# A change to a kernel

A Trainium2 kernel in raw Bass. Each change is traced through the code before it is run; then its result is given, and at the end why.

## The inputs

From the reference program:

~~~python
D_MODEL = 1024
BATCH = 1
SEQ = 512
DEPTH = 2
DEC_BATCH = 8
DEC_SEQ = 4
PAST_LEN = 4096
PAGE_SIZE = 128
N_EVEN = (DEPTH + 1) // 2
N_ODD = DEPTH // 2
N_VMIX = max(N_ODD - 1, 0)
MIX_A = D_MODEL // 2
H_A = 4
DV_A = MIX_A // H_A
DK_A = DV_A // 2
KA_DIM = H_A * DK_A
GK_RANK = 16
GK_NORM = 16.0
MIX_B = D_MODEL - MIX_A
H_B = 4
DV_B = MIX_B // H_B
N_B = 128
KB_DIM = H_B * N_B
SPLIT_SIZES = (KA_DIM, KA_DIM, MIX_A, MIX_A, GK_RANK, KB_DIM, KB_DIM, MIX_B, MIX_B)
IN_EVEN = sum(SPLIT_SIZES)
CHUNK = 64
LB_FLOOR = 1e-20
N_C = 64
H_C = D_MODEL // N_C
D_DECAY_LORA = 64
D_AAA_LORA = 64
D_MV_LORA = 32
D_GATE_LORA = 128
FFN_DIM = -(-8 * D_MODEL // (3 * 256)) * 256
PLE_DIM = 256
RMS_EPS = 1e-6
GN_EPS = 64e-5
kernel_name = 'gla_hgrn2_rwkv7_hybrid_step'
~~~

The reference program's inputs, by name, type and shape:

~~~text
x_prompt: float32 [1, 512, 1024]
x_sample: float32 [8, 4, 1024]
p_prompt: float32 [2, 1, 512, 256]
p_sample: float32 [2, 8, 4, 256]
state_gla: float32 [1, 8, 4, 64, 128]
state_hgrn: float32 [1, 8, 4, 128, 128]
state_rwkv: float32 [1, 8, 16, 64, 64]
state_shift: float32 [1, 8, 1024]
norm_mix: float32 [2, 1024]
norm_ffn: float32 [2, 1024]
norm_ple: float32 [2, 1024]
norm_final: float32 [1024]
w_in_even: float32 [1, 1024, 3600]
w_gk2: float32 [1, 16, 256]
b_gk: float32 [1, 256]
gla_norm: float32 [1, 128]
hgrn_gamma: float32 [1, 512]
hgrn_norm: float32 [1, 128]
w_out_even: float32 [1, 1024, 1024]
rw_mu: float32 [1, 6, 1024]
rw_wr: float32 [1, 1024, 1024]
rw_wk: float32 [1, 1024, 1024]
rw_wv: float32 [1, 1024, 1024]
rw_wo: float32 [1, 1024, 1024]
rw_w0: float32 [1, 1024]
rw_w1: float32 [1, 1024, 64]
rw_w2: float32 [1, 64, 1024]
rw_a0: float32 [1, 1024]
rw_a1: float32 [1, 1024, 64]
rw_a2: float32 [1, 64, 1024]
rw_v0: float32 [0, 1024]
rw_v1: float32 [0, 1024, 32]
rw_v2: float32 [0, 32, 1024]
rw_g1: float32 [1, 1024, 128]
rw_g2: float32 [1, 128, 1024]
rw_kk: float32 [1, 1024]
rw_ka: float32 [1, 1024]
rw_rk: float32 [1, 16, 64]
rw_lnw: float32 [1, 1024]
rw_lnb: float32 [1, 1024]
w_ffn_gate: float32 [2, 1024, 2816]
w_ffn_up: float32 [2, 1024, 2816]
w_ffn_down: float32 [2, 2816, 1024]
w_ple: float32 [2, 256, 1024]
w_ple_gate: float32 [2, 1024, 1024]
~~~

## The kernel

This version passes the check below. Parts that the changes do not touch are left out, as marked.

~~~python
from contextlib import ExitStack
import numpy as np
import concourse.bass as bass
from concourse import mybir
F32 = mybir.dt.float32
F32R = mybir.dt.float32r
ACT = mybir.ActivationFunctionType
ALU = mybir.AluOpType
ds = bass.ds
P = 128
D = 1024
KT = D // P
TP = 512
NB, ST = 8, 4
TS = NB * ST
T = TP + TS
# ... lines 17 to 28 left out
HC, NC = 16, 64
CO = 32
NCO = T // CO
# ... lines 32 to 35 left out
    def done(self, step):
        self.n += 1
        assert (self.name, step) not in self.seen, (self.name, step)
        self.seen[self.name, step] = self.n
        return self.sem, 1
# ... lines 41 to 44 left out
    def at(self, step):
        if self.known is not None:
            return self.sem, self.known[self.name, step]
        return self.sem, 1
# ... lines 49 to 61 left out
    for level in range(1, LEVELS + 1):
# ... lines 63 to 74 left out
    for level in range(1, 6):
# ... lines 76 to 85 left out
def trunk(nc, a, o, known, seen, stop=99):
    ctx = ExitStack()
    with ctx:
# ... lines 89 to 92 left out
        class Section:
            def __init__(self, name):
                def signal(by):
                    return Signal(sem(f"{name}_{by}"), f"{name}_{by}", seen, known)
# ... lines 97 to 100 left out
        xs = sb("x_split", [P, 2 * KT * T], F32R)
# ... lines 102 to 112 left out
        MIXC = 30016
        mix_byte = (nc.sbuf_base + 31) // 32 * 32
        mix = sb("mix", [P, MIXC])
        ps = ctx.enter_context(nc.psum_tensor("ps", [P, 8, 512], F32))
# ... lines 117 to 123 left out
        bank_free = [sem("banksA_read"), sem("banksB_read")]
# ... lines 125 to 133 left out
        X = (xh, xl)
# ... lines 135 to 163 left out
        used = {}
# ... lines 165 to 170 left out
        def each(eng, n, name, body, first=0):
# ... lines 172 to 214 left out
        def unit_products(pe, name, i, s, ready=None, freed=False):
# ... lines 216 to 219 left out
            pe.wait_ge(bank_free[s], use)
# ... lines 221 to 231 left out
        def pe_stage(pe, name, ready=None, freed=False):
# ... lines 233 to 236 left out
            first = 0
            if ready is not None:
                for s in range(len(units)):
                    unit_products(pe, name, 0, s, ready if s == 0 else None, freed and n == 1)
                first = 1
# ... lines 242 to 270 left out
        nrm = cols(38 * T, 2, T)
# ... lines 272 to 292 left out
        def act_embed(act):
            act.dma_start(ident[:, :], a["ident"][:, 0:P]).then_inc(x_in, 16)
            act.dma_start(xtok[:, 0:4, :], a["x_prompt"][0].rearrange("(a p) d -> p a d", p=P)).then_inc(x_in, 16)
            act.dma_start(xtok[0:TS, 4, :], a["x_sample"].rearrange("b t d -> (b t) d")).then_inc(x_in, 16)
# ... lines 297 to 378 left out
        def scaled(eng, signal, n, k):
# ... lines 380 to 383 left out
            if k >= 3:
                eng.wait_ge(*n.s.dve.at(f"l{k - 3}"))
            eng.tensor_tensor(n.y[:, k % 3, :], hT[:, k, :], n.rs, ALU.mult).then_inc(*signal.done(f"y{k}"))
# ... lines 387 to 438 left out
        def pe_even_in(pe):
# ... lines 440 to 442 left out
            for s in range(2):
                pe.wait_ge(bank_free[s], used["gk"][s])
            for j, (tt, half) in enumerate((t, k) for t in range(5) for k in range(2)):
                n = P if tt < 4 else TS
                if j >= 4:
                    pe.wait_ge(*E1.dve.at(f"vt{j - 4}"))
# ... lines 449 to 451 left out
                mm.then_inc(*E1.pe.done(f"vt{j}"))
            pe.wait_ge(bank_free[0], used["f_b"][0])
# ... lines 454 to 462 left out
        def act_even_in(act):
            act.dma_start(wgk2[0:16, :], a["w_gk2"][0]).then_inc(*E1.dma.loaded("wgk2"))
            decay = act_decay(act)
            for name, fn in (("v_a", None), ("i_b", None), ("gk", "gk"), ("f_b", None), ("k_a", None), ("q_a", None),
                             ("q_b", "q"), ("g_a", "g"), ("g_b", "g")):
                n, units = stages[name]
                for i in range(n):
                    for s in range(len(units)):
# ... lines 471 to 473 left out
                        if fn == "gk":
                            act.activation(two(lrT)[0:16], out2(s)[0:16], ACT.Copy).then_inc(bank_free[s], 1)
                        if fn == "q":
                            act.activation(two(qq[:, 2 + 2 * i + s, :]), out2(s), ACT.Silu).then_inc(bank_free[s], 1)
                        if fn == "g":
                            t = 2 * i + s + (4 if name == "g_b" else 0)
                            act.activation(two(gate[:, t, :]), out2(s), ACT.Silu).then_inc(bank_free[s], 1)
                        if fn == "g" or (name, i, s) == ("q_b", 1, 1):
                            next(decay, None)
        def dve_even_in(dve):
            decay = dve_decay(dve)
            for name, fn in (("v_a", 0), ("i_b", 4), ("gk", None), ("f_b", "f"), ("k_a", "k"), ("q_a", "qa"),
                             ("q_b", None), ("g_a", None), ("g_b", None)):
                n, units = stages[name]
                for i in range(n):
                    for s in range(len(units)):
# ... lines 490 to 492 left out
                        if fn in (0, 4):
                            t = fn + 2 * i + s
                            dve.tensor_copy(two(vT[:, t, :]), out2(s)).then_inc(bank_free[s], 1)
                        if fn == "f":
                            dve.tensor_copy(two(lg[:, 2 + 2 * i + s, :]), out2(s)).then_inc(bank_free[s], 1)
                        if fn == "k":
                            dve.tensor_copy(two(kk[:, s, :]), out2(s)).then_inc(bank_free[s], 1)
# ... lines 500 to 505 left out
                if name == "gk":
                    for j, (tt, half) in enumerate((t, k) for t in range(5) for k in range(2)):
                        nt = P if tt < 4 else TS
                        dve.wait_ge(*E1.pe.at(f"vt{j}"))
# ... lines 510 to 519 left out
        def dve_decay(dve):
# ... lines 521 to 530 left out
            dve.wait_ge(bank_free[0], used["k_a"][0])
            dve.wait_ge(bank_free[1], used["k_a"][1])
# ... lines 533 to 559 left out
            dve.wait_ge(*E2.act.at("kb"))
# ... lines 561 to 564 left out
            dve.wait_ge(bank_free[0], used["g_a"][0])
            dve.wait_ge(bank_free[1], used["g_a"][1])
# ... lines 567 to 573 left out
        def act_decay(act):
# ... lines 575 to 585 left out
            act.activation(kk[:, 2:6, :], kk[:, 2:6, :], ACT.Exp).then_inc(*E2.act.done("kb"))
# ... lines 587 to 619 left out
        def dve_scores(dve):
# ... lines 621 to 623 left out
            def factors(n):
                kt, level = steps[n]
# ... lines 626 to 632 left out
            def masked(j):
# ... lines 634 to 658 left out
                dve.tensor_tensor(mt[0:TS, 1, 0:96].rearrange("p (l t) -> p l t", l=3),
                                  ps[0:TS, b0 + 3, 256:352].rearrange("p (l t) -> p l t", l=3),
                                  lvmask[0:TS, 0:3, 0:TS], ALU.mult).then_inc(*E3.dve.done(f"s{h}"))
                dve.wait_ge(*E3.dve.at(f"s{h}"))
                dve.tensor_tensor(mt[0:TS, 1, 0:32], mt[0:TS, 1, 0:32], mt[0:TS, 1, 32:64], ALU.add).then_inc(
                    *E3.dve.done(f"s2{h}"))
                dve.wait_ge(*E3.dve.at(f"s2{h}"))
                dve.tensor_tensor(pT[0:TS, h, 4, 0:TS], mt[0:TS, 1, 0:32], mt[0:TS, 1, 64:96], ALU.add).then_inc(
                    *E3.dve.done(f"ps{h}"))
            done = 0
            for n in range(len(steps)):
                if n >= 1:
                    factors(n - 1)
                kt, level = steps[n]
# ... lines 673 to 697 left out
        def pe_scores(pe):
            for s in range(2):
                pe.wait_ge(bank_free[s], used["w_out"][s])
            pe.wait_ge(*E2.dve.at("qb"))
            pe.wait_ge(*E2.dve.at("kb3"))
            for j, (kt, h) in enumerate(jobs):
# ... lines 704 to 707 left out
                for level in range(LEVELS + 1):
                    left = kk[r0:r0 + dk, kt, :] if level == 0 else qk[r0:r0 + dk, level - 1, :]
                    right = qq[r0:r0 + dk, kt, :] if level == 0 else left
                    if level:
                        pe.wait_ge(*E3.dve.at(f"qk{steps.index((kt, level))}"))
# ... lines 713 to 724 left out
        def pe_chunks(pe):
            for j in range(KTILES):
# ... lines 727 to 734 left out
                pe.transpose(ps[0:TS, b0 + 1, 0:P], kk[:, j, TP:T], ident[:, :]).then_inc(*E4.pe.done(f"kt{j}"))
            pe.wait_ge(*E4.act.at(f"kt{KTILES - 1}"))
            pe.wait_ge(*E3.dve.at(f"qh{KTILES - 1}"))
            for c in range(NCE):
# ... lines 739 to 752 left out
                if c > 0:
                    even, odd = [0, 2], [1, 3]
                    for i, h in enumerate((even if r == 0 else odd) + [4, 5, 6, 7] + (odd if r == 0 else even)):
# ... lines 756 to 759 left out
                        mm = pe.matmul(ps[:, b0, h * CE:(h + 1) * CE], state[c % 2][r0:r0 + dk, kt, :],
                                       qq[r0:r0 + dk, kt, c * CE:(c + 1) * CE], start=False, stop=True,
                                       skip_group_check=True)
# ... lines 763 to 767 left out
            for kt in range(KTILES):
# ... lines 769 to 780 left out
                for h in heads_of[kt]:
# ... lines 782 to 786 left out
                    for b in range(NB):
                        mm = pe.matmul(ps[:, 3, h * TS + b * ST:h * TS + (b + 1) * ST], sst[kt][r0:r0 + dk, b, :],
                                       qq[r0:r0 + dk, kt, TP + b * ST:TP + (b + 1) * ST], start=False, stop=True,
                                       skip_group_check=True)
                    mm.then_inc(*E4.pe.done(f"so{h}"))
        def act_chunks(act):
            for j in range(KTILES):
# ... lines 794 to 799 left out
                act.activation(ktok[0:TS, 4, j * P:(j + 1) * P], ps[0:TS, b0 + 1, 0:P], ACT.Copy).then_inc(
# ... lines 801 to 813 left out
            act.activation(oT[:, :, TP:T], ps[:, 3, 0:8 * TS].rearrange("p (h t) -> p h t", h=8), ACT.Copy).then_inc(
# ... lines 815 to 839 left out
        def pool_chunks(pool):
# ... lines 841 to 846 left out
            def load(kt):
                parts = sample_state(("state_gla", "state_hgrn"), kt)
# ... lines 849 to 866 left out
        def masked_values(pool, h):
            if h >= 2:
                pool.wait_ge(*E4.pe.at(f"vx{h - 2}"))
            pool.tensor_tensor(vx[0:TS, h % 2, :, :],
                               vtok[0:TS, 4, h * DV:(h + 1) * DV].unsqueeze(1).to_broadcast([TS, NB, DV]),
                               batE[0:TS, :].unsqueeze(2).to_broadcast([TS, NB, DV]), ALU.mult).then_inc(
# ... lines 873 to 896 left out
        def head(act, h):
            act.wait_ge(*E5.dve.at(f"y{h}"))
            act.activation(xh[:, h, :], nrm[:, h % 2, :], ACT.Copy).then_inc(*E5.act.done(f"h{h}"))
# ... lines 900 to 927 left out
        def add_stage(name, ready, norm=None):
# ... lines 929 to 931 left out
            def act_part(act):
                def body(i, last):
                    for s in range(2):
                        act.wait_ge(mm_ok[s], used[name][s] + i + 1)
                        ahead(act_head, act, name, s, i, last)
                        if norm is not None:
                            act.wait_ge(bank_free[s], used[name][s] + i + 1)
                            square(act, norm, s, 2 * i + s)
                each(act, n, name, body)
            def dve_part(dve):
                if norm is not None:
                    clear_sum(dve, norm)
                def body(i, last):
                    for s in range(2):
                        dve.wait_ge(mm_ok[s], used[name][s] + i + 1)
                        h = hT[:, ds(2 * i + s, 1), :].rearrange("p one (h t) -> p (one h) t", h=2)
                        dve.tensor_tensor(h, h, out2(s), ALU.add).then_inc(bank_free[s], 1)
# ... lines 949 to 975 left out
        def tail_of(i):
# ... lines 977 to 981 left out
            def act_in(act):
# ... lines 983 to 987 left out
                act.dma_start(ptok[0:TS, 4, :], a["p_sample"][i].rearrange("b t d -> (b t) d")).then_inc(
# ... lines 989 to 1019 left out
            def up(half):
# ... lines 1021 to 1024 left out
                def act_part(act):
                    def body(j, last):
# ... lines 1027 to 1029 left out
                        act.activation(two(act_out), out2(0), ACT.Silu).then_inc(bank_free[0], 1)
                        act.wait_ge(bank_free[0], used[name][0] + j + 1)
# ... lines 1032 to 1037 left out
                def dve_part(dve):
                    def body(j, last):
                        ahead(dve_rest, dve, name, 0, j, last)
                        dve.wait_ge(bank_free[0], used[name][0] + j + 1)
# ... lines 1042 to 1045 left out
                        dve.sem_inc(bank_free[1], 1)
# ... lines 1047 to 1074 left out
            def act_ple(act):
                for j, it, s in tiles:
# ... lines 1077 to 1080 left out
                    act.activation(two(sig_out[:, s, :]), out2(s), ACT.Sigmoid).then_inc(bank_free[s], 1)
# ... lines 1082 to 1086 left out
            def dve_ple(dve):
                clear_sum(dve, norm_n)
                for j, it, s in tiles:
# ... lines 1090 to 1092 left out
                    dve.wait_ge(bank_free[s], used[name][s] + it + 1)
# ... lines 1094 to 1122 left out
        def pool_final(pool):
# ... lines 1124 to 1127 left out
            pool.dma_start(o["y_sample"].rearrange("b t d -> (b t) d"), ytok[0:TS, 4, :]).then_inc(out_sem, 16)
# ... lines 1129 to 1133 left out
        O1 = Section("odd_proj")
        O2 = Section("odd_quads")
        O3 = Section("odd_gate")
        kbF = mix[:, 0:8704].rearrange("p (i s t) -> p i s t", i=KT, s=2)
        qrF = mix[:, 8704:17408].rearrange("p (i s t) -> p i s t", i=KT, s=2)
        kb = mix[:, 0:8704].rearrange("p (i n s t) -> p i n s t", i=KT, n=NCO, s=2)
# ... lines 1140 to 1144 left out
        SC0 = 26112
# ... lines 1146 to 1160 left out
        quad = nc.alloc_sbuf_tensor_at("odd_quad", [P, 8704], F32, offset=xs_byte)
        vu = quad[:, 0:2048].rearrange("p (c g i v) -> p c g i v", c=2, g=2, i=KT)
        sc = quad[:, 4096:6144].rearrange("p (c g i t) -> p c g i t", c=2, g=2, i=KT)
        aT, xT, xx, bT, pp = (quad[:, 6144 + 512 * i:6144 + 512 * (i + 1)] for i in range(5))
        resetO = tab[:, 0:T]
        s16 = tab[0:HC, 0:T]
# ... lines 1167 to 1181 left out
        def act_mix2(act):
            act.wait_ge(*O0.pe.at(f"mix{KT - 1}"))
            act.activation(lw_.rearrange("p (h t) -> p h t", h=2), ps[0:64, 4:6, 0:TH], ACT.Tanh).then_inc(
                *O0.act.done("lw"))
            act.wait_ge(*O0.pe.at(f"mix{2 * KT - 1}"))
# ... lines 1187 to 1198 left out
        def dve_mix(dve):
# ... lines 1200 to 1206 left out
            for k in range(KT):
                x4 = xn[:, k, TP:T].rearrange("p (b t) -> p b t", t=ST)
# ... lines 1209 to 1217 left out
            for m, name in ((1, "lw"), (4, "la")):
                for k in range(KT):
                    j = (0 if m == 1 else KT) + k
                    if j >= 2:
                        dve.wait_ge(*O0.pe.at(f"mix{j - 2}"))
# ... lines 1223 to 1227 left out
            for i in range(KT):
# ... lines 1229 to 1232 left out
                dve.tensor_tensor_scan(qrF[:, i, 1, :], resetO, t, 0.0, ALU.mult, ALU.add).then_inc(
# ... lines 1234 to 1238 left out
        def pe_mix(pe):
            pe.wait_ge(*O0.dma.at("all"))
            pe.wait_ge(*norm_o.s.act.at("ln"))
            for m, w in enumerate((w1, a1)):
                for k in range(KT):
                    j = m * KT + k
                    pe.wait_ge(*O0.dve.at(f"mix{j}"))
# ... lines 1246 to 1248 left out
                    mm.then_inc(*O0.pe.done(f"mix{j}"))
            for s in range(2):
                pe.wait_ge(bank_free[s], used["rw_r"][s])
# ... lines 1252 to 1272 left out
        def mixed(dve, name, k):
# ... lines 1274 to 1277 left out
            else:
                dve.wait_ge(*O0.pe.at(f"mix{2 * KT - 1}"))
# ... lines 1280 to 1312 left out
        def plain(eng_split, name):
            def run(eng):
                for i, s, t, last in units_of(name):
                    eng.wait_ge(mm_ok[s], used[name][s] + i + 1)
# ... lines 1317 to 1324 left out
        def act_r(act):
            for i, s, t, last in units_of("rw_r"):
# ... lines 1327 to 1330 left out
                act.activation(two(kbF[:, t, 1, :]), out2(s), ACT.Copy).then_inc(bank_free[s], 1)
        def act_k(act):
            for i, s, t, last in units_of("rw_k"):
# ... lines 1334 to 1346 left out
                act.activation(e2, qrF[:, t, 1, :], ACT.Exp, scale=-1.0).then_inc(*O1.act.done(f"e2{t}"))
                act.activation(qrF[:, t, 1, :], qrF[:, t, 1, :], ACT.Exp)
                act.activation(qrF[:, t, 0, :], qrF[:, t, 0, :], ACT.Exp).then_inc(*O1.act.done(f"e{t}"))
                act.wait_ge(*O1.dve.at(f"be{t}"))
                act.activation(kb[:, t, :, 0, :], chunked(t2), ACT.Copy).then_inc(*O1.act.done(f"k0{t}"))
        def act_v(act):
            for i, s, t, last in units_of("rw_v"):
                act.wait_ge(mm_ok[s], used["rw_v"][s] + i + 1)
                ahead(act_head, act, "rw_v", s, i, last)
                if t == 1:
                    act.wait_ge(*O1.dve.at("n16"))
# ... lines 1358 to 1363 stand in the diff
                if t == 0:
                    pe.wait_ge(*O0.act.at(f"a{KT - 1}"))
                else:
                    k_sums(pe, t - 1)
# ... lines 1368 to 1383 stand in the diff
            if t == 0:
                pe.wait_ge(*O1.act.at("rs"))
                pe.wait_ge(*O1.dma.at("spread"))
            if t >= 3:
                pe.wait_ge(*O1.dve.at(f"nm{t - 3}"))
            pe.matmul(ps[:, 4 + t % 3, :], spread_n[:, t * P:(t + 1) * P], n16[:, 0:TP], start=True, stop=True).then_inc(
                *O1.pe.done(f"sp{t}"))
        def pool_spread(pool):
            pool.wait_ge(*O1.dve.at(f"end{KT - 1}"))
            pool.wait_ge(*O1.act.at(f"k0{KT - 1}"))
            pool.dma_start(spread_n, a["head_spread"]).then_inc(*O1.dma.loaded("spread"))
# ... lines 1395 to 1406 left out
        def dve_k(dve):
            for i, s, t, last in units_of("rw_k"):
# ... lines 1409 to 1423 left out
                dve.sem_inc(bank_free[s], 1)
# ... lines 1425 to 1439 left out
                dve.tensor_tensor(qrF[:, t, 0, :], t1, qrF[:, t, 0, :], ALU.mult)
                dve.wait_ge(*O1.dve.at(f"be{t}"))
                dve.tensor_tensor(kb[:, t, :, 1, :], chunked(t1), chunked(e2), ALU.mult).then_inc(*O1.dve.done(f"end{t}"))
            dve.wait_ge(*O1.pe.at(f"s{KT - 1}"))
            dve.tensor_scalar(two(n16), ps[0:HC, 4:6, 0:TH], 1e-24, None, ALU.max).then_inc(*O1.dve.done("n16"))
            dve.tensor_copy(two(s16), ps[0:HC, 6:8, 0:TH]).then_inc(*O1.dve.done("s16"))
        def act_g1(act):
            for i, s, t, last in units_of("rw_g1"):
                act.wait_ge(mm_ok[s], used["rw_g1"][s] + i + 1)
                ahead(act_head, act, "rw_g1", s, i, last)
                act.activation(two(gs), out2(s), ACT.Sigmoid).then_inc(bank_free[s], 1)
        def dve_v(dve):
            for i, s, t, last in units_of("rw_v"):
                dve.wait_ge(mm_ok[s], used["rw_v"][s] + i + 1)
                ahead(dve_rest, dve, "rw_v", s, i, last)
# ... lines 1455 to 1468 stand in the diff
            factors = ps[:, 4 + t % 3, :].rearrange("p (n t) -> p n t", t=CO)
            dve.tensor_tensor(kb[:, t, 0:NCO - 1, 1, :], kb[:, t, 0:NCO - 1, 1, :], factors, ALU.mult).then_inc(
                *O1.dve.done(f"nm{t}"))
        odd_parts = [
            dict(scalar=act_mix),
            norm_part(norm_o),
            dict(tensor=pe_mix, scalar=act_mix2, vector=dve_mix, gpsimd=pool_shift),
            dict(tensor=lambda e: pe_stage(e, "rw_r", x_ready("rw_r"), freed=True),
                 scalar=lambda e: (act_x(e, "rw_r"), act_r(e)), vector=lambda e: (dve_x(e, "rw_r"), dve_r(e))),
            dict(tensor=pe_k, scalar=act_k, vector=dve_k),
            dict(scalar=act_v, vector=dve_v, gpsimd=pool_spread),
        ]
        QUADS = TP // P
        slot_in = [sem("state_in_even"), sem("state_in_odd")]
        slot_out = [sem("state_out_even"), sem("state_out_odd")]
        id32 = mix[:, SC0 + 3072:SC0 + 3072 + CO]
        g2, spread = mix[:, 21760:21760 + D], mix[0:HC, 21760 + D:21760 + 2 * D]
        heads2 = [(g, i) for i in range(KT) for g in range(2)]
        def quad_shape(q):
            return (list(range(4)), P, 2, P) if q < QUADS else ([0], 64, 1, TS)
        def spots(q):
            js, _, ncp, _ = quad_shape(q)
            return [(2 * par + g, cp, g, i) for cp in range(ncp) for i in range(KT) for par in range(min(2, len(js)))
                    for g in range(2)]
        def level_count(q):
            return 5 if q < QUADS else 2
        def blocks(ap, q):
            js, pr, ncp, _ = quad_shape(q)
            return ap[0:pr, 0:256 * ncp].rearrange("p (c t) -> p c t", t=CO)
# ... lines 1498 to 1506 stand in the diff
        def key_rows(q, cp, i, g):
            return kb_by_token[:, i, 4 * q + 2 * cp + g, :] if q < QUADS else kb_sample[:, i, g, :]
# ... lines 1509 to 1527 stand in the diff
        def taken(by, q, kind, x):
# ... lines 1529 to 1539 stand in the diff
                if kind == "sc":
                    cp, g = x
                    for i in range(KT):
                        for par in range(min(2, len(js))):
                            n = 4 * q + 2 * cp + par
                            mm = pe.matmul(out[64 * par:64 * par + 64, i * 64:(i + 1) * 64],
# ... lines 1546 to 1551 stand in the diff
                    n = 4 * q + 2 * (x // 2)
                    for i in range(4):
                        mm = pe.transpose(out[0:pr, i * P:(i + 1) * P], kb[:, 4 * (x % 2) + i, n:n + (pr // 64), :, :],
                                          ident[:, :])
                elif kind == "P":
                    pe.wait_ge(*O2.dve.at(f"b{q}{x}"))
                    for tile, cp, g, i in spots(q):
                        mm = pe.matmul(at_block(out, tile, cp, i), at_block(bT, tile, cp, i), at_block(xx, tile, cp, i),
                                       start=True, stop=True)
                elif kind == "X":
                    pe.wait_ge(*O2.act.at(f"P{q}{x}"))
                    for tile, cp, g, i in spots(q):
                        mm = pe.matmul(at_block(out, tile, cp, i), at_block(pp, tile, cp, i),
                                       at_block(xTs[q % 2], tile, cp, i), start=True, stop=True)
                elif kind == "st":
# ... lines 1567 to 1570 left out
                else:
                    pe.wait_ge(*O2.act.at("st6"))
                    pe.wait_ge(*O2.dve.at("st7"))
                    for b in range(NB):
                        for i in range(KT):
                            for g in range(2):
                                r = slice(64 * g, 64 * g + 64)
                                o2 = out[r, i * 64:(i + 1) * 64].rearrange("p (s t) -> p s t", s=2)
                                mm = pe.matmul(o2[:, :, b * ST:(b + 1) * ST], hs[r, i, b, :],
                                               qr[r, i, NCO - 1, :, b * ST:(b + 1) * ST], start=True, stop=True)
                mm.then_inc(*O2.pe.done(part_name(q, kind, x)))
                read_by[bank] = lambda by=by, q=q, kind=kind, x=x: taken(by, q, kind, x)
# ... lines 1583 to 1588 stand in the diff
                    act.wait_ge(*O2.pe.at(name))
                    if kind == "vt":
                        for j in js:
                            act.activation(
                                vus[q % 2][64 * (j % 2):64 * (j % 2) + 32, j // 2, :, 0:4, :].rearrange("p g i v -> p i g v"),
                                ps[32 * j:32 * j + 32, bank, :].rearrange("p (i g v) -> p i g v", i=4, g=2),
                                ACT.Copy).then_inc(*O2.act.done(name if j == js[-1] else f"vt{q}_{j}"))
                    elif kind == "kt":
                        half = slice(4 * (x % 2), 4 * (x % 2) + 4)
                        n = 4 * q + 2 * (x // 2)
                        dst = kb_by_token[0:pr, half, n:n + 2, :] if q < QUADS else kb_sample[0:pr, half, :, :]
                        act.activation(dst, ps[0:pr, bank, :].rearrange("p (i g c) -> p i g c", i=4, g=2),
                                       ACT.Copy).then_inc(*O2.act.done(name))
                    elif kind == "P":
                        act.activation(pp[0:pr, 0:256 * ncp], ps[0:pr, bank, 0:256 * ncp], ACT.Copy).then_inc(
                            *O2.act.done(name))
                    else:
                        act.activation(hs[:, :, x, :], ps[:, bank, :].rearrange("p (i v) -> p i v", i=KT),
                                       ACT.Copy).then_inc(*O2.act.done(name))
# ... lines 1608 to 1613 stand in the diff
                return lvO[0:pr, level - 1, :].unsqueeze(1).to_broadcast([pr, nb, CO])
            if q == 0:
                for k in range(4):
                    r = slice(32 * k, 32 * k + 32)
                    mm = dve.tensor_copy(id32[r, :], ident[r, r])
                mm.then_inc(*O2.dve.done("id32"))
                dve.wait_ge(*O2.dve.at("id32"))
            for kind, x, by, bank in parts_of(q):
                if by == "dve":
                    name = part_name(q, kind, x)
                    dve.wait_ge(*O2.pe.at(name))
                    if kind == "sc":
                        dve.tensor_tensor(scs[q % 2][0:pr, x[0], x[1], :, :],
                                          ps[0:pr, bank, :].rearrange("p (i t) -> p i t", i=KT),
                                          scm[0:pr, q // QUADS, :].unsqueeze(1).to_broadcast([pr, KT, 64]),
                                          ALU.mult).then_inc(*O2.dve.done(name))
                        if x == (ncp - 1, 1):
# ... lines 1631 to 1637 left out
                            mm.then_inc(*O2.dve.done(f"aT{q}"))
                            dve.wait_ge(*O2.dve.at(f"aT{q}"))
                            dve.tensor_tensor(blocks(bT, q), blocks(aT, q), halving(1), ALU.mult).then_inc(
                                *O2.dve.done(f"b{q}1"))
                            dve.wait_ge(*O2.dve.at(f"b{q}1"))
                            dve.tensor_tensor(blocks(xTq, q), id32[0:pr].unsqueeze(1).to_broadcast([pr, nb, CO]),
                                              blocks(bT, q), ALU.subtract).then_inc(*O2.dve.done(f"X{q}1"))
                            next_level(dve, q, 2)
                    elif kind == "vt":
                        for j in js:
                            dve.tensor_copy(
                                vus[q % 2][64 * (j % 2):64 * (j % 2) + 32, j // 2, :, 4:8, :].rearrange("p g i v -> p i g v"),
                                ps[32 * j:32 * j + 32, bank, :].rearrange("p (i g v) -> p i g v", i=4, g=2)).then_inc(
                                *O2.dve.done(name if j == js[-1] else f"vt{q}_{j}"))
                    elif kind == "X":
                        dve.tensor_tensor(xTq[0:pr, 0:32 * nb], xTq[0:pr, 0:32 * nb], ps[0:pr, bank, 0:32 * nb],
                                          ALU.subtract).then_inc(*O2.dve.done(name))
                        if x < level_count(q):
                            next_level(dve, q, x + 1)
                    elif kind == "st":
                        dve.tensor_copy(hs[:, :, x, :], ps[:, bank, :].rearrange("p (i v) -> p i v", i=KT)).then_inc(
                            *O2.dve.done(name))
                    else:
                        dve.tensor_copy(rts, ps[:, bank, :].rearrange("p (i s t) -> p i s t", i=KT, s=2)).then_inc(
                            *O2.dve.done(name))
# ... lines 1663 to 1668 stand in the diff
                              lvO[0:pr, level - 1, :].unsqueeze(1).to_broadcast([pr, 8 * ncp, CO]), ALU.mult).then_inc(
                *O2.dve.done(f"b{q}{level}"))
        def go_on(preparation, n):
            for _ in range(n):
                next(preparation, None)
        def pe_chunk(pe, q, j, preparation):
            n, cp, par = 4 * q + j, j // 2, j % 2
            vu, sc, xT = vus[q % 2], scs[q % 2], xTs[q % 2]
            if j == 0:
                pe.wait_ge(*O2.act.at(f"kt{q}{2 * quad_shape(q)[2] - 1}"))
                pe.wait_ge(*O2.dve.at(f"X{q}{level_count(q)}"))
                pe.wait_ge(*O2.dve.at(f"vt{q}1"))
            rb, sample = 64 * par, q == QUADS
            for i in range(KT):
                for g in range(2):
                    mm = pe.matmul(ps[rb + 32 * g:rb + 32 * g + 32, 2 + g, i * NC:(i + 1) * NC],
                                   sc[rb:rb + 32, cp, g, i, 0:CO], vu[rb:rb + 32, cp, g, i, :],
                                   start=i == 0, stop=False, skip_group_check=True)
# ... lines 1687 to 1727 left out
            for i in range(KT):
                for g in range(2):
                    mm = pe.matmul(ps[64 * g:64 * g + 64, 6, i * CO:(i + 1) * CO], vu[r, cp, g, i, :],
                                   sc[r, cp, g, i, CO:2 * CO], start=n == 0 and i == 0, stop=True,
                                   skip_group_check=True)
            mm.then_inc(*O2.pe.done(f"o{n}"))
            go_on(preparation, 2)
        def act_chunks_odd(act, q, preparation):
            vu = vus[q % 2]
# ... lines 1737 to 1751 left out
        def dve_chunks_odd(dve, q, preparation):
            vu = vus[q % 2]
# ... lines 1754 to 1777 left out
        def pool_states(pool):
            pool.wait_ge(*O1.pe.at("sps"))
            pool.wait_ge(*O1.dve.at("s16"))
# ... lines 1781 to 1805 left out
        def dve_new_states(dve):
            dve.wait_ge(*O2.act.at(f"U{4 * QUADS}"))
            dve.wait_ge(*O2.dve.at(f"U{4 * QUADS}"))
# ... lines 1809 to 1829 left out
        def state_rows(eng, signal, b):
            half = 0 if signal is O2.act else 1
            eng.wait_ge(*O2.pe.at(f"so{b}"))
            if b >= 2:
                eng.wait_ge(slot_out[b % 2], 16 * (b // 2))
            elif half == 0:
                eng.wait_ge(*O2.pe.at(f"st{NB - 2 + b}"))
            dst = lio[64 * (b % 2):64 * (b % 2) + 64, half * 512:half * 512 + 512]
            src = ps[0:64, 2 + 2 * (b % 2) + half, :]
            if half == 0:
                eng.activation(dst, src, ACT.Copy).then_inc(*signal.done(f"so{b}"))
# ... lines 1841 to 1847 stand in the diff
                pool.wait_ge(*O2.act.at(f"so{b}"))
                pool.wait_ge(*O2.dve.at(f"so{b}"))
                dst = o["rwkv_sample"][0, b] if b < NB else o["rwkv_prompt"][0, 0]
                pool.dma_start(dst.rearrange("h v k -> v h k"),
                               lio[64 * (b % 2):64 * (b % 2) + 64, :].rearrange("p (h k) -> p h k", h=HC)).then_inc(
# ... lines 1853 to 1858 left out
        def act_ogate(act):
            act.wait_ge(*O2.pe.at(f"so{NB}"))
            act.wait_ge(*O2.act.at(f"o{4 * QUADS}"))
            def outputs(i):
                if i >= 2:
                    act.wait_ge(*O3.dve.at(f"xc{i - 2}"))
                act.activation(ot[:, i % 2, :], qrF[:, i, 0, :], ACT.Copy).then_inc(*O3.act.done(f"o{i}"))
            outputs(0)
            act.wait_ge(*O3.dma.at("all"))
            act.wait_ge(*O1.dve.at("s16"))
# ... lines 1869 to 1969 left out
            if k == 0:
                pe.wait_ge(*O3.dve.at(f"y{KT - 1}"))
            pe.wait_ge(*O3.dve.at(f"l{k}"))
        out_odd = add_stage("rw_o", o_ready, norm_f1)
        def states_out(eng):
# ... lines 1975 to 1982 stand in the diff
                go_on(preparation, len(parts_of(QUADS - 1)))
# ... lines 1984 to 1992 stand in the diff
            dict(tensor=pe_ogate, scalar=act_ogate, vector=dve_ogate),
            dict(tensor=out_odd[0], scalar=lambda e: (out_odd[1](e), states_out(e)), vector=out_odd[2]),
        ]
        OUTS = 2 + 5
        tail_parts = [tail_of(0), tail_of(1)]
        todo = [
            dict(sync=lambda e: [sp_stage(e, n) for n in order[:order.index("rw_r")]]),
            dict(vector=first_counts),
            dict(tensor=pe_embed, scalar=act_embed, vector=dve_embed),
            dict(scalar=lambda e: [act_head(e, "v_a", s, 0) for s in range(2)],
                 vector=lambda e: [dve_rest(e, "v_a", s, 0) for s in range(2)]),
            norm_part(norm0),
            dict(tensor=pe_even_in, scalar=act_even_in, vector=dve_even_in),
            dict(tensor=pe_scores, scalar=act_scores, vector=dve_scores, gpsimd=pool_scores),
            dict(tensor=pe_chunks, scalar=act_chunks, vector=dve_chunks, gpsimd=pool_chunks),
            dict(tensor=pe_gate, scalar=act_gate, vector=dve_gate),
            dict(tensor=out_even[0], scalar=out_even[1], vector=out_even[2]),
            dict(scalar=act_hgrn_out),
# ... lines 2011 to 2074 left out
~~~

## The check

Each version is built for the chip and then run in the instruction-level simulator with its race detector on. The run must end, and the outputs must be finite and agree with the reference within bounds. A version can fail by a data race, a semaphore race, a deadlock, NaN or inf, wrong values, a read of memory that it has not written, or a refusal by the build. The simulator fills memory that was never written with NaN and refuses most reads of bytes that still belong to an earlier tile.

## Change 1, to the kernel above

~~~diff
--- before.py
+++ after.py
@@ -1358,6 +1358,9 @@
                     act.activation(n16, n16, ACT.Ln, scale=float(2.0 ** 17)).then_inc(*O1.act.done("ln"))
                     act.wait_ge(*O1.act.at("ln"))
                     act.activation(n16, n16, ACT.Exp, scale=-0.5, bias=bias17[0:HC]).then_inc(*O1.act.done("rs"))
+                if t == 0:
+                    early["act"] = act_prepare(act, 0)
+                go_on(early["act"], parts_after.get(t, 0))
         def pe_k(pe):
             for i, s, t, last in units_of("rw_k"):
                 unit_products(pe, "rw_k", i, s, x_ready("rw_k") if t == 0 else None, t == KT - 1)
@@ -1368,16 +1371,20 @@
             pe_stage(pe, "rw_g1", x_ready("rw_g1"), freed=True)
             unit_products(pe, "rw_v", 0, 0, x_ready("rw_v"))
             k_sums(pe, KT - 1)
+            early["pe"] = pe_prepare(pe, 0)
             for i, s, t, last in units_of("rw_v")[1:]:
                 unit_products(pe, "rw_v", i, s)
-                if t >= 2:
-                    spread_norm(pe, t - 2)
-            for t in range(KT - 2, KT):
-                spread_norm(pe, t)
-            for t in range(KT):
-                mm = pe.matmul(ps[:, 7, t * TS:(t + 1) * TS], spread_n[:, t * P:(t + 1) * P], n16[:, TP:T],
-                               start=t == 0, stop=t == KT - 1, skip_group_check=True)
-            mm.then_inc(*O1.pe.done("sps"))
+                for tile in spread_after.get(t, ()):
+                    spread_norm(pe, tile)
+                if t == 4:
+                    for tile in range(KT):
+                        mm = pe.matmul(ps[:, 7, tile * TS:(tile + 1) * TS], spread_n[:, tile * P:(tile + 1) * P],
+                                       n16[:, TP:T], start=tile == 0, stop=tile == KT - 1, skip_group_check=True)
+                    mm.then_inc(*O1.pe.done("sps"))
+                go_on(early["pe"], parts_after.get(t, 0))
+        early = {}
+        spread_after = {2: (0, 1, 2), 3: (3, 4, 5), 4: (6, 7)}
+        parts_after = {5: 2, 6: 2, 7: 1}
         n16 = e1[0:HC, :]
         spread_n = mix[0:HC, SC0 + 2 * T:SC0 + 2 * T + D]
         def spread_norm(pe, t):
@@ -1455,14 +1462,17 @@
                 if t == 0:
                     dve.wait_ge(*O1.dve.at(f"rw_vl{KT - 1}"))
                 dve.tensor_copy(two(vF[:, t, :]), out2(s)).then_inc(bank_free[s], 1)
-                if t >= 2:
-                    normed(dve, t - 2)
-            for t in range(KT - 2, KT):
-                normed(dve, t)
-            dve.wait_ge(*O1.pe.at("sps"))
-            tails = ps[:, 7, 0:KT * TS].rearrange("p (i t) -> p i t", i=KT)
-            dve.tensor_tensor(qrF[:, :, 0, TP:T], qrF[:, :, 0, TP:T], tails, ALU.mult)
-            dve.tensor_tensor(kb[:, :, NCO - 1, 1, :], kb[:, :, NCO - 1, 1, :], tails, ALU.mult).then_inc(*O1.dve.done("nrm"))
+                if t == 0:
+                    early["dve"] = dve_prepare(dve, 0)
+                for tile in spread_after.get(t, ()):
+                    normed(dve, tile)
+                if t == 4:
+                    dve.wait_ge(*O1.pe.at("sps"))
+                    tails = ps[:, 7, 0:KT * TS].rearrange("p (i t) -> p i t", i=KT)
+                    dve.tensor_tensor(qrF[:, :, 0, TP:T], qrF[:, :, 0, TP:T], tails, ALU.mult)
+                    dve.tensor_tensor(kb[:, :, NCO - 1, 1, :], kb[:, :, NCO - 1, 1, :], tails, ALU.mult).then_inc(
+                        *O1.dve.done("nrm"))
+                go_on(early["dve"], parts_after.get(t, 0))
         def normed(dve, t):
             dve.wait_ge(*O1.pe.at(f"sp{t}"))
             dve.tensor_tensor(qrF[:, t, 0, 0:TP], qrF[:, t, 0, 0:TP], ps[:, 4 + t % 3, :], ALU.mult)
@@ -1498,9 +1508,13 @@
         def at_block(ap, tile, cp, i):
             c = (cp * KT + i) * CO
             return ap[32 * tile:32 * tile + 32, c:c + CO]
-        vus = [vu, mix[:, 21760:23808].rearrange("p (c g i v) -> p c g i v", c=2, g=2, i=KT)]
-        scs = [sc, quad[:, 2048:4096].rearrange("p (c g i t) -> p c g i t", c=2, g=2, i=KT)]
-        xTs = [xT, mix[:, 23808:24320]]
+        vus = [vu, quad[:, 2048:4096].rearrange("p (c g i v) -> p c g i v", c=2, g=2, i=KT)]
+        scs = [mix[:, 21760:23808].rearrange("p (c g i t) -> p c g i t", c=2, g=2, i=KT), sc]
+        xTs = [mix[:, 23808:24320], xT]
+        def scratch(q):
+            if q > 0:
+                return aT, xx, bT, pp
+            return mix[:, 24320:24832], mix[:, 24832:25344], mix[:, 25344:25856], mix[:, SC0:SC0 + 512]
         kb_by_token = mix[:, 0:8704].rearrange("p (i n c) -> p i n c", i=KT, n=NCO)
         kb_sample = mix[:, 24320:25344].rearrange("p (i g c) -> p i g c", i=KT, g=2)
         read_by = {}
@@ -1509,19 +1523,25 @@
         def parts_of(q):
             ncp = quad_shape(q)[2]
             parts = [("sc", (cp, g), "dve") for cp in range(ncp) for g in range(2)]
-            parts += [("vt", 0, "act"), ("vt", 1, "dve")]
-            keys = [("kt", j, "act") for j in range(2 * ncp)]
-            for level in range(2, level_count(q) + 1):
-                parts.append(("P", level, "act"))
-                parts += keys[0:1]
-                parts.append(("X", level, "dve"))
-                parts += keys[1:2]
-                keys = keys[2:]
+            vt = [("vt", 0, "act"), ("vt", 1, "dve")]
+            kt = [("kt", j, "act") for j in range(2 * ncp)]
+            levels = [[("P", level, "act"), ("X", level, "dve")] for level in range(2, level_count(q) + 1)]
+            if q == 0:
+                parts += levels[0] + vt
+                for j, pair in enumerate(levels[1:]):
+                    parts += [pair[0], kt[j], pair[1]]
+                parts += kt[len(levels) - 1:]
+            elif q < QUADS:
+                (p2, x2), (p3, x3), (p4, x4), (p5, x5) = levels
+                parts += vt + [p2, kt[0], x2, kt[1], p3, kt[2], x3, kt[3], p4, x4, None, p5, None, x5]
+            else:
+                parts += vt + [levels[0][0], kt[0], levels[0][1], kt[1]]
             if q >= 3:
                 parts += [("st", b, "dve" if b % 2 else "act") for b in range(4 * q - 12, 4 * q - 8)]
             if q == QUADS:
                 parts.append(("rts", 0, "dve"))
-            return [(kind, x, by, k % 2) for k, (kind, x, by) in enumerate(parts)]
+            first = 6 if q == 0 else 0
+            return [(*part, first + k % 2) if part else (None, 0, None, 0) for k, part in enumerate(parts)]
         def part_name(q, kind, x):
             return {"sc": lambda: f"sc{q}{x[0]}{x[1]}", "st": lambda: f"st{x}", "rts": lambda: "rts"}.get(
                 kind, lambda: f"{kind}{q}{x}")()
@@ -1529,11 +1549,14 @@
             return (O2.act if by == "act" else O2.dve).at(part_name(q, kind, x))
         def pe_prepare(pe, q):
             js, pr, ncp, nt = quad_shape(q)
+            aT, xx, bT, pp = scratch(q)
             if q == 0:
-                for s in range(2):
-                    pe.wait_ge(bank_free[s], used["rw_o"][s])
                 pe.wait_ge(*O1.dve.at("nrm"))
+                pe.wait_ge(*O1.dve.at("s16"))
             for kind, x, by, bank in parts_of(q):
+                if kind is None:
+                    yield
+                    continue
                 if bank in read_by:
                     pe.wait_ge(*read_by[bank]())
                 out = ps[:, bank, :]
@@ -1546,6 +1569,9 @@
                                            kb[64 * g:64 * g + 64, i, n, :, :], qr[64 * g:64 * g + 64, i, n, :, :],
                                            start=True, stop=True)
                 elif kind == "vt":
+                    if q == 0:
+                        for s in range(2):
+                            pe.wait_ge(bank_free[s], used["rw_o"][s])
                     for i in range(4):
                         mm = pe.transpose(out[0:nt, i * P:(i + 1) * P], vF[:, 4 * x + i, q * P:q * P + nt], ident[:, :])
                 elif kind == "kt":
@@ -1583,6 +1609,7 @@
                 yield
         def act_prepare(act, q):
             js, pr, ncp, nt = quad_shape(q)
+            aT, xx, bT, pp = scratch(q)
             for kind, x, by, bank in parts_of(q):
                 if by == "act":
                     name = part_name(q, kind, x)
@@ -1608,6 +1635,7 @@
                 yield
         def dve_prepare(dve, q):
             js, pr, ncp, nt = quad_shape(q)
+            aT, xx, bT, pp = scratch(q)
             nb = 8 * ncp
             xTq = xTs[q % 2]
             def halving(level):
@@ -1663,6 +1691,7 @@
                 yield
         def next_level(dve, q, level):
             _, pr, ncp, _ = quad_shape(q)
+            aT, xx, bT, pp = scratch(q)
             dve.wait_ge(*O2.dve.at(f"X{q}{level - 1}"))
             dve.transpose(xx[0:pr, 0:256 * ncp], xTs[q % 2][0:pr, 0:256 * ncp])
             dve.tensor_tensor(blocks(bT, q), blocks(aT, q),
@@ -1841,7 +1870,7 @@
             else:
                 eng.tensor_copy(dst, src).then_inc(*signal.done(f"so{b}"))
         def pool_out(pool):
-            pool.wait_ge(*O2.pe.at(f"o{4 * QUADS - 1}"))
+            pool.wait_ge(*O2.pe.at(f"o{4 * QUADS}"))
             pool.dma_start(g2, a["rw_g2"][0]).then_inc(*O3.dma.loaded("g2"))
             pool.dma_start(spread, a["head_spread"]).then_inc(*O3.dma.loaded("all"))
             for b in range(NB + 1):
@@ -1975,8 +2004,8 @@
             eng.wait_ge(slot_out[0], 16 * (NB // 2 + 1))
             eng.wait_ge(slot_out[1], 16 * (NB // 2))
         odd_late = [dict(gpsimd=pool_states)]
-        def all_quads(eng, prepare, chunks):
-            go_on(prepare(eng, 0), len(parts_of(0)))
+        def all_quads(eng, name, prepare, chunks):
+            go_on(early[name], len(parts_of(0)))
             for q in range(QUADS + 1):
                 preparation = prepare(eng, q + 1) if q < QUADS else iter(())
                 chunks(eng, q, preparation)
@@ -1984,9 +2013,9 @@
         def pe_chunks_odd(pe, q, preparation):
             for j in quad_shape(q)[0]:
                 pe_chunk(pe, q, j, preparation)
-        odd_late += [dict(tensor=lambda e: all_quads(e, pe_prepare, pe_chunks_odd),
-                          scalar=lambda e: all_quads(e, act_prepare, act_chunks_odd),
-                          vector=lambda e: all_quads(e, dve_prepare, dve_chunks_odd))]
+        odd_late += [dict(tensor=lambda e: all_quads(e, "pe", pe_prepare, pe_chunks_odd),
+                          scalar=lambda e: all_quads(e, "act", act_prepare, act_chunks_odd),
+                          vector=lambda e: all_quads(e, "dve", dve_prepare, dve_chunks_odd))]
         odd_late += [
             dict(tensor=pe_new_states, scalar=lambda e: [state_rows(e, O2.act, b) for b in range(NB + 1)],
                  vector=dve_new_states, gpsimd=pool_out),
~~~

### Trace

1. Hunks in order.
 - `act_v`: creates `early["act"]` at t=0, then advances it by `parts_after`.
 - `pe_k`/rw_v: `spread_norm` is regrouped (`spread_after`: t=2, 3, 4), "sps" moves to t=4 (bank 7), and quad-0 parts follow units 5, 6, 7.
 - `dve_v`: the same regrouping for `normed` and "nrm".
 - `vus`, `scs`, `xTs` swap places, and `scratch(q)` puts quad 0's aT, xx, bT, pp in `mix`.
 - `parts_of`: new order, `None` parts, and banks 6/7 for q=0.
 - `pe_prepare`: waits "nrm" and "s16" first; the rw_o `bank_free` waits move to "vt".
 - `scratch` unpacked in four functions.
 - `pool_out`: waits o16 instead of o15.
 - `all_quads`: resumes the early generators.

2. Regrouped norms: can they deadlock? PE after unit 2 issues sp0..2. sp0 waits "rs" (ACT at t=1, fed by n16) and the spread DMA. DVE at t=2 runs `normed` 0..2, giving nm0..2. PE after unit 3 issues sp3..5, waiting nm0..2; DVE at t=3 gives nm3..5. PE after unit 4 issues sp6 and sp7, waiting nm3 and nm4, then "sps". DVE at t=4 waits sp6, sp7, sps and gives "nrm". Every wait points to an earlier issue, so there is no cycle.

3. sp2 now comes after unit 2 instead of unit 4 and writes bank 4+2=6. Does it race with `dve.tensor_copy(two(s16), ps[0:HC, 6:8, 0:TH])`? sp2 waits no nm. Unit 2 is (i=1, s=0), and `unit_products` waits `bank_free[0]` to reach its use count. That count takes in the increment of vF t=0's copy, which DVE issues after s16. The Trainium skill states strict FIFO for VectorE, so the copy's completion follows s16's read. Banks 4 and 5 are covered by n16 → rs, and bank 7 ("sps") by nm0, which DVE also issues after s16. This closes.

4. Early parts, q=0. The list is sc00, sc01, sc10, sc11, P2, X2, vt0, vt1, P3, kt0, X3, P4, kt1, X4, P5, kt2, X5, kt3: 18 parts. `parts_after = {5: 2, 6: 2, 7: 1}` runs five of them early.
 - t=5: PE waits nrm (DVE issued it at t=4), then sc00 in bank 6 and sc01 in 7. DVE writes id32 and reads both.
 - t=6: sc10 waits sc00's reader and sc11 waits sc01's. DVE then forms aT, b01, X01 and calls `next_level(dve, q, 2)`, which signals b02.
 - t=7: PE P2 waits b02 and sc10's reader; ACT copies P2.
 Each `go_on` follows that unit's matmul or copy, and DVE's `ahead` for the coming weights stands before its `go_on`. No cycle.

5. Are banks 6/7 free then? The last spread reader of bank 6 is `normed(5)` and that of bank 7 is the tails multiplication, both no later than "nrm". rw_v's `out2(s)` pairs lie in banks 0-3, since the spread products hold 4-6 and "sps" holds 7. Later, `pe_chunk` writes bank 6 in chunk 0 only after its waits on X05 (k=16, bank 6) and kt03 (k=17, bank 7), the last users of both. Quad 1 goes back to banks 0/1 with no `read_by` entry there. PE has by then waited `bank_free[s], used["rw_o"][s]` in vt of q=0, so rw_v's readers are done.

6. Are kb and qr complete for sc? The normed multiplications finish at "nrm". Slot 0 of kb (`k0{t}`) is ordered through `pool_spread`, which waits `k0{KT - 1}` before the DMA that sp0 waits for. Among these parts vF is read only in vt, after the rw_o counts. Closed.

7. Does an early write hit `xs`, still read by units 6 and 7? `odd_quad` stands at `xs_byte`, 8704 words, exactly the size of `xs`. Quad 0's early destinations are scs[0] = mix 21760:23808, xTs[0] = 23808:24320, aT 24320:24832, xx 24832:25344, bT 25344:25856, and pp 26112:26624. None is in `quad`. vus[0] is in `quad`, but vt carries the rw_o waits, which imply that all rw_v products finished. Quad 1's `quad` writes follow that on PE.

8. Who holds the `mix` words before? vF ends at 17408+4352=21760 on its size, so the early destinations lie behind it. spread_n is 27200:28224, clear of pp. n16's address is left out, but its last read is "sps", before nrm and so before any prepare write. id32 at 29184 is written on DVE after the "sps" wait. The tenants of 25344:25856 and SC0:SC0+512 (possibly `gs` or `lio`) are in left-out lines; nothing printed shows an overlap. `pool_states` now starts earlier, after "sps" at t=4; its destination is left out too.

9. Later reuse: kb_sample 24320:25344 is written in quad 4's kt, far after quad 0's scratch was read, and PE order carries that. xTs[0] stops at 24320, so it does not touch kb_sample. g2 and spread fill 21760:23808, now scs[0], whose last user is quad 4 (even). `pool.wait_ge(*O2.pe.at(f"o{4 * QUADS}"))` is o16, after chunk 16's last `sc` product. Quad 4 needs no g2, so no cycle arises.

10. Shapes and names: `vus[1]` is quad 2048:4096 = 2·2·8·64, and scs has the same size. `scratch` slices are [128,512] float32, as before. aT, xx, bT, pp are unpacked in pe_prepare, act_prepare, dve_prepare and next_level; pe_chunk takes only vu, sc and xT. `early` is filled in act_v, pe_k and dve_v, which stand before `all_quads` in each stream.

11. Quads 1 to 3: k = 14 P4 (bank 0), 15 X4 (1), 16 None, 17 P5 (1), 18 None, 19 X5 (1). P5 waits X4's reader; X5 waits `O2.act` P5. `None` yields on PE, and ACT and DVE match no engine and yield too, so the three generators stay in step. Was a tight neighbour added? Formerly P4, X4, P5, X5 were adjacent; now only P4 and X4 are. Quad 3 has 24 parts with st, and the drain uses `len(parts_of(QUADS - 1))` = 24. Quad 4 has 2+2+4+4+1=13. All parts run.

12. kt order: q=0's kt overwrites kb rows for n 0..3 only after every sc product of q=0, by PE order and ACT's wait on the kt transpose. chunk 0 waits kt03, X05 and vt01; vt00 precedes kt03 on ACT. Closed.

13. Weighing: no printed line gives a fault. The riskiest new access is the early use of banks 6/7 together with `mix` scratch while rw_v still runs. It is closed by the "nrm" and "s16" waits, and `quad` by the moved rw_o waits. What remains is the unseen tenants of 25344:25856 and SC0:SC0+512. The forecast is a pass.

Verdict before the run: it passes the check (chance of passing: 80 in 100).

### Result

The version passed the check. It also gave the right result on a Trainium2 chip.

## Why change 1 passed

A near version failed with a data race:

~~~text
RaceCondition: Single-core race (core 0)
WRITE(odd_quad_55) without proper synchronization with prior op READ(x_split) which is PE instruction #7570, but this WRITE is only synchronized with PE instructions through #7551.
Prior Instruction I-6647 :  PE Matmult out=[dt.float32@ps_set:[[4096, 128], [1, 272]]] in=[dt.float32r@x_split_set+4352:[[8704, 128], [1, 272]], dt.float32r@w_head_set:[[2816, 128], [1, 128]]] start_tensor_calc=False stop_tensor_calc=False tile_size=(128, 128) tile_position=(0, 0) 
[cut]
~~~

From that version to this one:

~~~diff
--- before.py
+++ after.py
@@ -1509,7 +1509,11 @@
             c = (cp * KT + i) * CO
             return ap[32 * tile:32 * tile + 32, c:c + CO]
-        vus = [vu, mix[:, 21760:23808].rearrange("p (c g i v) -> p c g i v", c=2, g=2, i=KT)]
-        scs = [sc, quad[:, 2048:4096].rearrange("p (c g i t) -> p c g i t", c=2, g=2, i=KT)]
-        xTs = [xT, mix[:, 23808:24320]]
+        vus = [vu, quad[:, 2048:4096].rearrange("p (c g i v) -> p c g i v", c=2, g=2, i=KT)]
+        scs = [mix[:, 21760:23808].rearrange("p (c g i t) -> p c g i t", c=2, g=2, i=KT), sc]
+        xTs = [mix[:, 23808:24320], xT]
+        def scratch(q):
+            if q > 0:
+                return aT, xx, bT, pp
+            return mix[:, 24320:24832], mix[:, 24832:25344], mix[:, 25344:25856], mix[:, SC0:SC0 + 512]
         kb_by_token = mix[:, 0:8704].rearrange("p (i n c) -> p i n c", i=KT, n=NCO)
         kb_sample = mix[:, 24320:25344].rearrange("p (i g c) -> p i g c", i=KT, g=2)
@@ -1546,4 +1550,5 @@
         def pe_prepare(pe, q):
             js, pr, ncp, nt = quad_shape(q)
+            aT, xx, bT, pp = scratch(q)
             if q == 0:
                 pe.wait_ge(*O1.dve.at("nrm"))
@@ -1605,4 +1610,5 @@
         def act_prepare(act, q):
             js, pr, ncp, nt = quad_shape(q)
+            aT, xx, bT, pp = scratch(q)
             for kind, x, by, bank in parts_of(q):
                 if by == "act":
@@ -1630,4 +1636,5 @@
         def dve_prepare(dve, q):
             js, pr, ncp, nt = quad_shape(q)
+            aT, xx, bT, pp = scratch(q)
             nb = 8 * ncp
             xTq = xTs[q % 2]
@@ -1685,4 +1692,5 @@
         def next_level(dve, q, level):
             _, pr, ncp, _ = quad_shape(q)
+            aT, xx, bT, pp = scratch(q)
             dve.wait_ge(*O2.dve.at(f"X{q}{level - 1}"))
             dve.transpose(xx[0:pr, 0:256 * ncp], xTs[q % 2][0:pr, 0:256 * ncp])
@@ -1863,5 +1871,5 @@
                 eng.tensor_copy(dst, src).then_inc(*signal.done(f"so{b}"))
         def pool_out(pool):
-            pool.wait_ge(*O2.pe.at(f"o{4 * QUADS - 1}"))
+            pool.wait_ge(*O2.pe.at(f"o{4 * QUADS}"))
             pool.dma_start(g2, a["rw_g2"][0]).then_inc(*O3.dma.loaded("g2"))
             pool.dma_start(spread, a["head_spread"]).then_inc(*O3.dma.loaded("all"))
~~~

Quad 0's preparation now runs while rw_v's last units are still being multiplied, and those units read `x_split`. `quad` is placed at `offset=xs_byte` and has 8704 words, as many as `x_split` (2·8·544). A quad-0 result stored there can therefore overwrite operands still in use.

This version keeps the five early parts out of it: `scs`, `xTs` and `scratch(q)` give quad 0 words of `mix` for scores, xT, aT, xx, bT and pp. Only `vus[0]` stays in `quad`. Its "vt" part first waits `bank_free[s], used["rw_o"][s]`, which follows every rw_v copy and so every rw_v product.

The near version had `scs = [sc, ...]` and `xTs = [xT, ...]`, with aT, xx, bT and pp in `quad`. Its message names a write to `odd_quad_55` against PE read #7570 of `x_split`, with PE synchronized only through #7551. The read starts at word 4352. The sc00 part would write words 4096 to 4607 of `quad`, so that DVE write is the likely one; the write's instruction is cut off. The wait on the score product covers PE up to that product, not the rw_v matmuls issued behind it. The overlap comes from the code, the missing order from the message.

The trace in hindsight. Step 7 decided it: it names the alias of `quad` and `xs`, finds none of quad 0's early destinations in `quad`, and closes `vus[0]` by the moved rw_o waits; the near version's message confirms that risk. Step 5's "banks 0-3" for rw_v is an inference, since the definition of `out2` is left out. Step 8 rested on left-out lines for the start of vF, the address of n16, the tenants of 25344:25856 and of SC0:SC0+512, and the destination of `pool_states`; the pass shows no conflict there in the simulated run.

To carry over. When preparation is moved ahead into a stage whose matmuls still run, map each early destination onto the operands those later matmuls read, aliases by byte offset included; a wait on an earlier PE product does not cover matmuls issued after it.
